# A change to a kernel

A Trainium2 kernel in Tile. Each change is traced through the code before it is run; then its result is given, and at the end why.

## The inputs

From the reference program:

~~~python
D_MODEL = 1024
BATCH = 1
SEQ = 512
DEPTH = 2
EPS = 1e-6
DA_HEADS = 8
DA_QK_DIM = 64
DA_V_DIM = 2 * DA_QK_DIM
DA_WIDTH = DA_HEADS * DA_V_DIM
Q_BLOCK = 128
ML_HEADS = 4
ML_QK_DIM = 128
ML_V_DIM = 256
ML_WIDTH = ML_HEADS * ML_V_DIM
ML_CHUNK = 128
CONV_WIDTH = 4
SG_GROUPS = 8
SG_CHUNK = 128
SG_WIDTH = 2 * D_MODEL
SG_GROUP_DIM = SG_WIDTH // SG_GROUPS
EVEN_SIZES = (
    DA_HEADS * 2 * DA_QK_DIM,
    DA_HEADS * 2 * DA_QK_DIM,
    DA_WIDTH,
    DA_WIDTH,
    2 * ML_HEADS * ML_QK_DIM,
    ML_WIDTH,
    ML_HEADS,
    ML_HEADS,
    ML_WIDTH,
    ML_WIDTH,
)
EVEN_IN = sum(EVEN_SIZES)
ODD_SIZES = (SG_WIDTH, SG_WIDTH, SG_WIDTH)
ODD_IN = sum(ODD_SIZES)
DEPTH_2 = 1
N_META = 16
CONV_WIDTH_2 = 3
D_CONV = D_MODEL
CONV_GROUPS = 16
SB_HEAD_DIM = 64
SB_HEADS = 16
D_ATTN = SB_HEADS * SB_HEAD_DIM
N_BRANCH = 2
D_IN = 3 * D_CONV + 3 * D_ATTN + N_BRANCH * D_MODEL
D_FF = 2816
RMS_EPS = 1e-6
_drawn_inputs = setup_inputs
def setup_inputs(seed=0):
    out = dict(first_inputs(seed))
    for name, value in second_inputs(seed + 1).items():
        if name != "x":
            out[name + "_2"] = value
    return out
def setup_inputs(seed=0):
    import zlib
    import numpy as np
    out = dict(_drawn_inputs(seed))
    spreads = {}
    factors = {'l0_b_igate': 64.0,
     'l0_conv_b': 3.16,
     'l0_lambda_q2': 5.565,
     'l0_lambda_k2': 27.493,
     'b_gate_2': 8.0,
     'l0_lambda_q1': 64.0,
     'l0_lambda_k1': 64.0}
    for name, (base, spread) in spreads.items():
        noise = np.random.default_rng([zlib.crc32(name.encode()), seed]).standard_normal(out[name].shape)
        drawn = base * np.exp(spread * noise) if base else spread * noise
        out[name] = __import__('jax').numpy.asarray(drawn.astype(out[name].dtype))
    for name, factor in factors.items():
        out[name] = (out[name] * factor).astype(out[name].dtype)
    return out
~~~

## The kernel

This version passes the check below. Parts that the changes do not touch are left out, as marked.

~~~python
from contextlib import ExitStack
import concourse.bass as bass
import concourse.tile as tile
from concourse import mybir
from concourse._compat import with_exitstack
F32 = mybir.dt.float32
F32R = mybir.dt.float32r
BF16 = mybir.dt.bfloat16
AF = mybir.ActivationFunctionType
ALU = mybir.AluOpType
AX = mybir.AxisListType
PSUM = bass.MemoryType.PSUM
EPS = 1e-6
MARK = lambda n: None
NEG = -1.0e30
SET_LN_EXP = 6
SET_GELU = 11
SET_SIGMOID = 2
NBANK = {"mm": 3, "at": 5}
D = 1024
S = 512
KT = 8
META = 16
L2 = 528
Q0 = 12
NQ = 516
HQ = 258
FF = 2816
@with_exitstack
def kernel_body(ctx: ExitStack, tc: tile.TileContext, a, out):
    nc = tc.nc
    V, A, G, T = nc.vector, nc.scalar, nc.gpsimd, nc.tensor
    pp = ctx.enter_context(tc.tile_pool(name="pp", bufs=1, space=PSUM))
    dr = ctx.enter_context(tc.tile_pool(name="dr", bufs=1, space=bass.MemoryType.DRAM))
    const = ctx.enter_context(tc.tile_pool(name="const", bufs=1))
    xsp = ctx.enter_context(tc.tile_pool(name="xsp", bufs=18))
    wrp = ctx.enter_context(tc.tile_pool(name="wrp", bufs=3))
    wsp = ctx.enter_context(tc.tile_pool(name="wsp", bufs=3))
    nrm = ctx.enter_context(tc.tile_pool(name="nrm", bufs=1))
    def load_set(set_id):
        ins = mybir.InstLoadActFuncSet(
            name=nc.get_next_instruction_name(), act_func_set_id=set_id,
            engine=mybir.EngineType.Activation, ins=[], outs=[])
        tc.keep_in_program_order(A.add_instruction(ins))
    def pst(tag, n=512, name="ps"):
        return pp.tile([128, n], F32, tag=tag, name=name, bufs=NBANK[tag])
    def split(src, hi, lo):
        A.copy(hi, src)
        V.tensor_tensor(lo, src, hi.bitcast(F32), op=ALU.subtract)
    def split_scaled(src, sc, hi, lo):
        A.activation(hi, src, AF.Copy, scale=sc)
        V.scalar_tensor_tensor(lo, src, sc, hi.bitcast(F32), op0=ALU.mult, op1=ALU.subtract)
    def load_w(w, k0, nk, c0, ncol):
        raw = wrp.tile([128, nk, ncol], F32, tag="wraw", name="wraw")
        nc.sync.dma_start(raw, w[k0 * 128:(k0 + nk) * 128, c0:c0 + ncol].rearrange("(k p) c -> p k c", p=128))
        return raw
    def split_w(raw, pool=None, tag=""):
        pool = pool or wsp
        sh = list(raw.shape)
        hi = pool.tile(sh, F32R, tag="whi" + tag, name="whi")
        lo = pool.tile(sh, F32R, tag="wlo" + tag, name="wlo")
        split(raw, hi, lo)
        return hi, lo
    def mm3(ps, ah, al, bh, bl, first, last, **kw):
        T.matmul(ps, lhsT=ah, rhs=bh, start=first, stop=False, **kw)
        T.matmul(ps, lhsT=ah, rhs=bl, start=False, stop=False, **kw)
        T.matmul(ps, lhsT=al, rhs=bh, start=False, stop=last, **kw)
    def w_cols(w, c0, n):
        for c in range(c0, c0 + n, 128):
            yield split_w(load_w(w, 0, KT, c, 128))
    def proj(wt, xs, c0, n):
        ps = pst("mm", n)
        wh, wl = wt
        for k in range(KT):
            mm3(ps, wh[:, k, :], wl[:, k, :], xs[k][0][:, c0:c0 + n], xs[k][1][:, c0:c0 + n], k == 0, k == KT - 1)
        return ps
    def ctile(shape, dt=F32, name="c"):
        return const.tile(shape, dt, tag=name, name=name)
    MARK('init')
    load_set(SET_LN_EXP)
    ones = ctile([128, 128], name="ones")
    G.memset(ones, 1.0)
    ident = ctile([128, 128], name="ident")
    G.affine_select(ident, ones, pattern=[[1, 128]], compare_op=ALU.is_equal, fill=0.0, base=0, channel_multiplier=-1)
    identb = ctile([128, 128], BF16, name="identb")
    A.copy(identb, ident)
    epsc = ctile([128, 1], name="epsc")
    G.memset(epsc, EPS)
    onesr = ctile([128, 128], F32R, name="onesr")
    A.copy(onesr, ones)
    def mask(name, n, base, cm, step, op, fill):
        m = ctile([128, n], BF16, name=name)
        with tc.tile_pool(name="scr_" + name, bufs=1) as scr:
            f = scr.tile([128, n], F32, name="f")
            G.memset(f, 0.0)
            G.affine_select(f, f, pattern=[[step, n]], compare_op=op, fill=fill, base=base, channel_multiplier=cm)
            A.copy(m, f)
        return m
    m_qs = mask("m_qs", 128, 0, 1, -1, ALU.is_ge, NEG)
    m_sq = mask("m_sq", 128, 0, 1, -1, ALU.is_gt, NEG)
    m_mt = mask("m_mt", META, Q0, 1, -1, ALU.is_gt, NEG)
# ... lines 102 to 109 left out
    def pv(name, i):
        c = col0[name] + i
        return pcol[:, c:c + 1]
    hd = dr.tile([KT, 128, L2], F32, name="hd")
    h = [None] * KT
    def new_h(pool):
        for i in range(KT):
            h[i] = pool.tile([128, L2], F32, tag=f"h{i}", name=f"h{i}")
    def load_h(pool, c0, n):
        new_h(pool)
        for i in range(KT):
            G.dma_start(h[i][:, c0:c0 + n], hd[i][:, c0:c0 + n])
    def save_h(i, c0, n):
        G.dma_start(hd[i][:, c0:c0 + n], h[i][:, c0:c0 + n])
    def new_xs():
        return (xsp.tile([128, L2], F32R, tag="xs", name="xh"), xsp.tile([128, L2], F32R, tag="xs", name="xl"))
    def make_xs(i, gname, c0, n, st):
        xh, xl = new_xs()
        hs = h[i][:, c0:c0 + n]
        split_scaled(hs, pv(gname, i), xh[:, :n], xl[:, :n])
        if i == 0:
            st["acc"] = nrm.tile([128, L2], F32, tag="acc", name="acc")
            G.tensor_tensor(st["acc"][:, :n], hs, hs, op=ALU.mult)
        else:
            sq = nrm.tile([128, L2], F32, tag="sq", name="sq", bufs=2)
            A.activation(sq[:, :n], hs, AF.Square)
            G.tensor_tensor(st["acc"][:, :n], st["acc"][:, :n], sq[:, :n], op=ALU.add)
        return xh, xl
    def rsqrt_rows(ps, dst, width):
        A.activation(dst, ps, AF.Ln, scale=1.0 / width, bias=epsc[:, 0:1])
        A.activation(dst, dst, AF.Exp, scale=-0.5)
    def stats_bc(acc, n, width):
        r = nrm.tile([128, L2], F32, tag="rbc", name="rbc")
        step = n if n <= 512 else n // 2
        for o in range(0, n, step):
            ps = pst("at", step, "ps_st")
            T.matmul(ps, lhsT=ones, rhs=acc[:, o:o + step], start=True, stop=True)
            rsqrt_rows(ps, r[:, o:o + step], width)
        return r
    def stats_tok(acc, width):
        ps = pst("at", 4, "ps_rt")
        for t in range(4):
            T.matmul(ps[:, t:t + 1], lhsT=acc[:, t * 128:(t + 1) * 128], rhs=ones[:, 0:1], start=True, stop=True)
        r = nrm.tile([128, 4], F32, tag="rtok", name="rtok")
        rsqrt_rows(ps, r, width)
        return r
    def sigmoid_exp(d, pool, tag, bufs, n):
        s = pool.tile([128, n], F32, tag=tag, name="sg", bufs=bufs)
        V.tensor_scalar(s, d, -80.0, None, op0=ALU.max)
        A.activation(s, s, AF.Exp, scale=-1.0)
        A.activation(s, s, AF.Ln, bias=1.0)
        A.activation(s, s, AF.Exp, scale=-1.0)
        return s
    def post_norm(yo, acc, c0, n, gname, nxt):
        r = stats_bc(acc, n, D)
        for i in range(KT):
            V.scalar_tensor_tensor(yo[i][:, :n], yo[i][:, :n], pv(gname, i), r[:, :n], op0=ALU.mult, op1=ALU.mult)
            V.tensor_tensor(h[i][:, c0:c0 + n], h[i][:, c0:c0 + n], yo[i][:, :n], op=ALU.add)
            nxt(i)
    def evac_y(ps_list, i, st, yt=None):
        if yt is None:
            yt = xsp.tile([128, L2], F32, tag="xs", name="yo")
        o = 0
        if i == 0:
            st["acc"] = nrm.tile([128, L2], F32, tag="acc", name="acc2")
        for ps in ps_list:
            m = ps.shape[-1]
            A.copy(yt[:, o:o + m], ps)
            if i == 0:
                A.activation(st["acc"][:, o:o + m], ps, AF.Square)
            else:
                sq = nrm.tile([128, L2], F32, tag="sq", name="sq", bufs=2)
                A.activation(sq[:, :m], ps, AF.Square)
                V.tensor_tensor(st["acc"][:, o:o + m], st["acc"][:, o:o + m], sq[:, :m], op=ALU.add)
            o += m
        return yt
    def out_proj(w, nk, y, st):
        yo = []
        for tags in (("at",) * 4, ("mm", "mm", "mm", "at")):
# ... lines 189 to 202 left out
    st = {}
    with tc.tile_pool(name="start", bufs=1) as sp:
        xt = []
        for t in range(4):
            x_t = sp.tile([128, D], F32, tag=f"xt{t}", name=f"xt{t}")
            nc.sync.dma_start(x_t, a["x"][0, t * 128:(t + 1) * 128, :])
            xt.append(x_t)
        prow = [sp.tile([128, 128], F32, tag=f"prow{i}", name=f"prow{i}") for i in range(2)]
# ... lines 211 to 233 left out
        xs = []
# ... lines 235 to 241 left out
        mt = sp.tile([META, D], F32, tag="meta", name="mt")
        A.dma_start(mt, a["meta_tokens_2"])
        psm = pp.tile([128, KT, META], F32, tag="at", name="ps_m", bufs=5)
# ... lines 245 to 249 left out
        lam4 = sp.tile([1, 4, 64], F32, tag="lam4", name="lam4")
        for i, nm in enumerate(("l0_lambda_q1", "l0_lambda_q2", "l0_lambda_k1", "l0_lambda_k2")):
            A.dma_start(lam4[:, i, :], a[nm].rearrange("(o c) -> o c", o=1))
        lam2 = sp.tile([1, 2, 64], F32, tag="lam2", name="lam2")
        V.tensor_tensor(lam2, lam4[:, 0:2, :], lam4[:, 2:4, :], op=ALU.mult)
        lamr = sp.tile([1, 4], F32, tag="lamr", name="lamr")
# ... lines 256 to 259 left out
        ps = pst("at", 4, "ps_lam")
# ... lines 261 to 271 left out
        rt = stats_tok(st["acc"], D)
    def tok_proj(w, c0, xs):
        halves = [split_w(load_w(w, k, 4, c0, 256)) for k in (0, 4)]
        for t in range(4):
            ps = pst("mm", 256, "ps_v")
            for k in range(KT):
                wh, wl = halves[k // 4]
                c = slice(t * 128, (t + 1) * 128)
                mm3(ps, xs[k][0][:, c], xs[k][1][:, c], wh[:, k % 4, :], wl[:, k % 4, :], k == 0, k == KT - 1)
            yield t, ps
    w = a["l0_w_in"]
    with ExitStack() as l0:
        yp = l0.enter_context(tc.tile_pool(name="y0", bufs=1))
        y = [yp.tile([128, S], F32, tag=f"y{i}", name=f"y{i}") for i in range(16)]
        with tc.tile_pool(name="l0", bufs=1) as lp:
            def lt(tag, bufs=1, n=S, dt=F32, p=128, name=None):
                return lp.tile([p, n] if isinstance(n, int) else [p] + list(n), dt, tag=tag, name=name or tag, bufs=bufs)
            def v_proj(c0):
                vh = lt("vh", 2, (4, 256), F32R)
                vl = lt("vl", 2, (4, 256), F32R)
                for t, ps in tok_proj(w, c0, xs):
                    split_scaled(ps, rt[:, t:t + 1], vh[:, t, :], vl[:, t, :])
                return vh, vl
            def silu_gate(ps):
                z = lt("t", 2)
                V.tensor_tensor(z, ps, rb, op=ALU.mult)
                sg = sigmoid_exp(z, lp, "sg", 3, S)
                G.tensor_tensor(sg, sg, z, op=ALU.mult)
                return sg
# ... lines 301 to 352 left out
            V.tensor_copy(acol, ps)
            def row_bc(src, hd_, masked=False):
                ps = pst("at", S, "ps_bc")
                T.matmul(ps, lhsT=sel[:, hd_, :], rhs=src, start=True, stop=not masked)
                if masked:
                    T.matmul(ps, lhsT=identb, rhs=m_st.rearrange("p a b -> p (a b)"), start=False, stop=True)
                return ps
            def qk_proj(c0, ti, nm):
                ps = proj(next(w_cols(w, c0, 128)), xs, 0, S)
                t_ = lt("t", 2)
# ... lines 363 to 519 left out
        with tc.tile_pool(name="h1", bufs=1) as hp:
# ... lines 521 to 525 left out
            def nxt(i):
                xs.append(make_xs(i, "l1_pre_g", META, S, st2))
                save_h(i, META, S)
# ... lines 529 to 532 left out
    rt = stats_tok(st2["acc"], D)
    load_set(SET_GELU)
    with ExitStack() as l1:
        yp = l1.enter_context(tc.tile_pool(name="y1", bufs=1))
        y = [yp.tile([128, S], F32, tag=f"y{i}", name=f"y{i}") for i in range(16)]
        with tc.tile_pool(name="l1", bufs=1) as lp:
            def lt(tag, bufs=1, n=S, dt=F32, p=128, name=None):
                return lp.tile([p, n] if isinstance(n, int) else [p] + list(n), dt, tag=tag, name=name or tag, bufs=bufs)
# ... lines 541 to 562 left out
            for g in range(8):
# ... lines 564 to 591 left out
                for m in range(2):
# ... lines 593 to 595 left out
                    A.activation(th, z, AF.Tanh, scale=0.5)
                    V.scalar_tensor_tensor(th, th, 1.0, z, op0=ALU.add, op1=ALU.mult)
                    V.scalar_tensor_tensor(y[2 * g + m], th, 0.5, vs[m], op0=ALU.mult, op1=ALU.mult)
        MARK('L1out')
        with tc.tile_pool(name="h2", bufs=1) as hp:
            load_h(hp, 0, L2)
            st = {}
            yo = out_proj(a["l1_w_out"], 16, y, st)
            load_set(SET_LN_EXP)
            st2 = {}
            xs = []
            def nxt(i):
                xs.append(make_xs(i, "g_pre_mix_2", 0, L2, st2))
                save_h(i, 0, L2)
            post_norm(yo, st["acc"], META, S, "l1_post_g", nxt)
    w = a["w_in_2"][0]
    with ExitStack() as b2:
        my = b2.enter_context(tc.tile_pool(name="my", bufs=1))
        rb = stats_bc(st2["acc"], L2, D)
        load_set(SET_SIGMOID)
        def proj2(wt, xs, c0, hn):
            return [proj(wt, xs, c0, hn), proj(wt, xs, c0 + hn, hn)]
        def evac_r(pss, c0, hn, dst):
            for i, ps in enumerate(pss):
                V.tensor_tensor(dst[:, i * hn:(i + 1) * hn], ps, rb[:, c0 + i * hn:c0 + (i + 1) * hn], op=ALU.mult)
        def yot():
            return [my.tile([128, NQ], F32R, tag="yo", name="yo", bufs=16) for _ in range(2)]
        part = [my.tile([128, NQ], F32, tag=f"part{i}", name=f"part{i}") for i in range(KT)]
        mx = tc.alloc_tile_pool(name="mx", bufs=1)
        def mt_(tag, bufs=1, n=NQ, dt=F32, p=128):
            return mx.tile([p, n] if isinstance(n, int) else [p] + list(n), dt, tag=tag, name=tag, bufs=bufs)
        MARK('MXconv')
        yc = []
        bw, cw, hw = (w_cols(w, o, D) for o in (0, 1024, 2048))
        for m in range(KT):
            cc = mt_("t1", 2, L2)[:, :NQ]
            evac_r(proj2(next(cw), xs, Q0, HQ), Q0, HQ, cc)
            hc = mt_("t2", 2)
            evac_r(proj2(next(hw), xs, Q0, HQ), Q0, HQ, hc)
            G.tensor_tensor(cc, cc, hc, op=ALU.mult)
            V.tensor_scalar(hc, cc, pv("conv_w_mix_2", 16 + m), None, op0=ALU.mult)
            for tp in (1, 2):
                V.scalar_tensor_tensor(hc[:, tp:], cc[:, :NQ - tp], pv("conv_w_mix_2", (2 - tp) * 8 + m), hc[:, tp:],
                                       op0=ALU.mult, op1=ALU.add)
            bt = mt_("t3", 1, L2)[:, :NQ]
            evac_r(proj2(next(bw), xs, Q0, HQ), Q0, HQ, bt)
            V.tensor_tensor(bt, bt, hc, op=ALU.mult)
            yh, yl = yot()
            split(bt, yh, yl)
            yc.append((yh, yl))
        def gated(gate_c0, bi, wp, src, emit):
            gw = w_cols(w, gate_c0, D)
            pw = w_cols(wp, 0, D)
            for m in range(KT):
                gt = mt_("t1", 2, L2)[:, :NQ]
                evac_r(proj2(next(gw), xs, Q0, HQ), Q0, HQ, gt)
                A.activation(gt, gt, AF.Sigmoid, bias=pv("b_gate_2", bi * 8 + m))
                emit(m, proj2(next(pw), src, 0, HQ), gt)
        def emit_conv(m, pss, sg):
            for i, ps in enumerate(pss):
                V.tensor_tensor(part[m][:, i * HQ:(i + 1) * HQ], ps, sg[:, i * HQ:(i + 1) * HQ], op=ALU.mult)
        MARK('MXpc')
        gated(6144, 0, a["w_proj_conv_2"][0], yc, emit_conv)
        MARK('MXatt')
        vbuf = []
        for i in range(2):
            t4 = [mt_(f"v{i}{p}", 1, (4, 256), F32R) for p in "hl"]
            t1 = [mt_(f"vm{i}{p}", 1, 256, F32R, META) for p in "hl"]
            for x_ in t4 + t1:
                G.memset(x_.bitcast(F32), 0.0)
            vbuf.append((t4, t1))
        ot = []
        kw, vw, qw = (w_cols(w, o, D) for o in (4096, 5120, 3072))
        for m in range(KT):
            kt = mt_("t1", 2, L2)
            evac_r(proj2(next(kw), xs, 0, 264), 0, 264, kt)
            kh, kl = mt_("kh", 2, L2, F32R), mt_("kl", 2, L2, F32R)
            split(kt, kh, kl)
            qt = mt_("t2", 2)
            evac_r(proj2(next(qw), xs, Q0, HQ), Q0, HQ, qt)
            qh, ql = mt_("qh", 2, NQ, F32R), mt_("ql", 2, NQ, F32R)
            split_scaled(qt, 0.125, qh, ql)
            vt = mt_("t3", 1, L2)
            evac_r(proj2(next(vw), xs, 0, 264), 0, 264, vt)
            (vh, vl), (vmh, vml) = vbuf[m % 2]
            ps = pst("at", S, "ps_vt").rearrange("p (a b) -> p a b", a=4)
            for b in range(4):
                T.transpose(ps[:, b, :], vt[:, META + b * 128:META + (b + 1) * 128], ident)
            pm = pst("at", 128, "ps_vm")
            T.transpose(pm[:META, :], vt[:, :META], ident)
            for hh in range(2):
                sc = slice(hh * 64, hh * 64 + 64)
                dc = slice(hh * 192, hh * 192 + 64)
                split(ps[:, :, sc], vh[:, :, dc], vl[:, :, dc])
                split(pm[:META, sc], vmh[:, dc], vml[:, dc])
            po = pst("at", S, "ps_o")
            first = True
            amts = []
            for hh in range(2):
                pr = slice(64 * hh, 64 * hh + 64)
                vc = slice(hh * 128, hh * 128 + 128)
                pa = pst("at", S, "ps_am")
                for qb in range(4):
                    n = 128 * (qb + 1)
                    nk = META + n
                    qs = slice(4 + 128 * qb, 4 + n)
                    ps = pst("at", S, "ps_z")
                    fc = mt_("fc", 3, 530)
                    bt = mt_("bt", 3, L2)
                    if nk <= S:
                        parts = [(ps, 0, nk)]
                    else:
                        parts = [(pst("at", META, "ps_zm"), 0, META), (ps, META, n)]
                    for p_, k0, kn in parts:
                        has_diag = k0 + kn == nk
                        mm3(p_[:, :kn], qh[pr, qs], ql[pr, qs], kh[pr, k0:k0 + kn], kl[pr, k0:k0 + kn], True, not has_diag)
                        if has_diag:
                            T.matmul(p_[:, kn - 128:kn], lhsT=identb, rhs=m_sq, start=False, stop=True)
                        A.activation(fc[:, k0:k0 + kn], p_[:, :kn], AF.Sigmoid, scale=-1.0)
                        A.activation(bt[:, k0:k0 + kn], p_[:, :kn], AF.Sigmoid)
                    G.memset(fc[:, nk:nk + 1], 1.0)
                    V.tensor_tensor_scan(out=fc[:, nk - 1::-1], data0=fc[:, nk - 1::-1], data1=fc[:, nk - 1::-1],
                                         initial=1.0, op0=ALU.mult, op1=ALU.bypass)
                    V.tensor_tensor(bt[:, :nk], bt[:, :nk], fc[:, 1:nk + 1], op=ALU.mult)
                    pt = pst("at", S, "ps_aT")
                    for s in range(qb + 1):
                        T.transpose(pt[:, s * 128:(s + 1) * 128], bt[:, META + s * 128:META + (s + 1) * 128], ident)
                    T.transpose(pa[:META, qb * 128:n], bt[:, :META], ident)
                    ah, al = mt_("ah", 2, S, F32R), mt_("al", 2, S, F32R)
                    split(pt[:, :n], ah[:, :n], al[:, :n])
                    for s in range(qb + 1):
                        ss = slice(s * 128, (s + 1) * 128)
                        mm3(po[:, qb * 128:n], vh[:, s, vc], vl[:, s, vc], ah[:, ss], al[:, ss], first, False,
                            skip_group_check=True)
                        first = False
                amh, aml = mt_("amh", 1, S, F32R, META), mt_("aml", 1, S, F32R, META)
                split(pa[:META, :], amh, aml)
                mm3(po, vmh[:, vc], vml[:, vc], amh, aml, False, hh == 1, skip_group_check=True)
            fm, bm = mt_("fm", 1, (2, META + 1)), mt_("bm", 1, (2, META))
            G.memset(fm[:, :, META:META + 1], 1.0)
            for hh in range(2):
                pr = slice(64 * hh, 64 * hh + 64)
                zm = pst("at", META, "ps_zq")
                mm3(zm, qh[pr, 0:128], ql[pr, 0:128], kh[pr, :META], kl[pr, :META], True, False)
                T.matmul(zm, lhsT=identb, rhs=m_mt, start=False, stop=True)
                A.activation(fm[:, hh, :META], zm, AF.Sigmoid, scale=-1.0)
                A.activation(bm[:, hh, :], zm, AF.Sigmoid)
            for hh in range(2):
                V.tensor_tensor_scan(out=fm[:, hh, META - 1::-1], data0=fm[:, hh, META - 1::-1],
                                     data1=fm[:, hh, META - 1::-1], initial=1.0, op0=ALU.mult, op1=ALU.bypass)
            V.tensor_tensor(bm, bm, fm[:, :, 1:], op=ALU.mult)
            pa = pst("at", 8, "ps_aq")
            for hh in range(2):
                T.transpose(pa[:META, hh * 4:hh * 4 + 4], bm[0:4, hh, :], ident[0:4, 0:4])
            aqh, aql = mt_("aqh", 1, 8, F32R, META), mt_("aql", 1, 8, F32R, META)
            split(pa[:META, :], aqh, aql)
            pq = pst("at", 4, "ps_oq")
            for hh in range(2):
                vc = slice(hh * 128, hh * 128 + 128)
                mm3(pq, vmh[:, vc], vml[:, vc], aqh[:, hh * 4:hh * 4 + 4], aql[:, hh * 4:hh * 4 + 4], hh == 0, hh == 1)
            oh, ol = yot()
            split(pq, oh[:, :4], ol[:, :4])
            split(po, oh[:, 4:], ol[:, 4:])
            ot.append((oh, ol))
        def emit_attn(m, pss, sg):
            for i, ps in enumerate(pss):
                s_ = slice(i * HQ, (i + 1) * HQ)
                V.tensor_tensor(sg[:, s_], ps, sg[:, s_], op=ALU.mult)
            G.tensor_tensor(part[m], part[m], sg, op=ALU.add)
        MARK('MXpa')
        gated(7168, 1, a["w_proj_attn_2"][0], ot, emit_attn)
        MARK('MXout')
        mg = []
        for m in range(KT):
            xh, xl = new_xs()
            split(part[m], xh[:, :NQ], xl[:, :NQ])
            mg.append((xh, xl))
        st = {}
        yo = []
        load_set(SET_LN_EXP)
        mx.release()
        mx_h = b2.enter_context(tc.tile_pool(name="h3", bufs=1))
        load_h(mx_h, Q0, NQ)
        ow = w_cols(a["w_out_2"][0], 0, D)
        for m in range(KT):
            yo.append(evac_y(proj2(next(ow), mg, 0, HQ), m, st, part[m]))
        st2 = {}
        xs = []
        def nxt(i):
            xs.append(make_xs(i, "g_pre_ffn_2", Q0, NQ, st2))
            save_h(i, Q0, NQ)
        post_norm(yo, st["acc"], Q0, NQ, "g_post_mix_2", nxt)
        rb = stats_bc(st2["acc"], NQ, D)
    MARK('FFup')
    load_set(SET_GELU)
    with ExitStack() as ff:
        fp = ff.enter_context(tc.tile_pool(name="fp", bufs=2))
        act = [fp.tile([128, S], F32, tag=f"act{i}", name=f"act{i}", bufs=1) for i in range(22)]
        gpb = fp.tile([128, D], F32, tag="gpb", name="gpb", bufs=1)
        wu = a["w_up_gate_2"][0]
        uw, gw = w_cols(wu, 0, FF), w_cols(wu, FF, FF)
        for m in range(22):
            wt = next(uw)
            u = fp.tile([128, NQ], F32, tag="u", name="u")
            for i in range(2):
                ps = proj(wt, xs, i * HQ, HQ)
                V.tensor_tensor(u[:, i * HQ:(i + 1) * HQ], ps, rb[:, i * HQ:(i + 1) * HQ], op=ALU.mult)
            cv = fp.tile([128, S], F32, tag="cv", name="cv")
# ... lines 804 to 811 left out
        ht = [fp.tile([128, D], F32, tag=f"ht{t}", name=f"ht{t}", bufs=1) for t in range(4)]
        for i in range(KT):
            hl = fp.tile([128, S], F32, tag="hl", name="hl")
# ... lines 815 to 820 left out
        for i in range(2):
            grow = nrm.tile([128, L2], F32, tag="sq", name="grow", bufs=2)
# ... lines 823 to 830 left out
        pss = [[pst(next(tags), S, "ps_d") for _ in range(2)] for _ in range(4)]
        def down(k, t, ah, al, wh, wl):
            for i in range(2):
                cs = slice(i * 512, (i + 1) * 512)
                mm3(pss[t][i], ah[:, t * 128:(t + 1) * 128], al[:, t * 128:(t + 1) * 128], wh[:, cs], wl[:, cs],
                    k == 0, k == 21)
        held = []
# ... lines 838 to 847 left out
        for t in range(4):
            for k, *ops in held:
                down(k, t, *ops)
            sq = nrm.tile([128, L2], F32, tag="sq", name="sq", bufs=2)[:, :S]
            ss = fp.tile([128, 3], F32, tag="ss", name="ss")
# ... lines 853 to 856 left out
            for i in range(2):
                cs = slice(i * 512, (i + 1) * 512)
                o_ = fp.tile([128, S], F32, tag="u", name="o_")
# ... lines 860 to 862 left out
_INS = [
# ... lines 864 to 869 left out
def kernel(**inputs):
# ... lines 871 to 875 left out
    for name in _INS:
        arr = _np.ascontiguousarray(inputs[name])
        arrays[f"in_{name}_dram"] = arr
        aps[name] = nc.dram_tensor(f"in_{name}_dram", arr.shape, mybir.dt.from_np(arr.dtype), kind="ExternalInput").ap()
    out = nc.dram_tensor("out_0_dram", (1, S, D), F32, kind="ExternalOutput").ap()
# ... lines 881 to 885 left out
~~~

## The check

Each version is built for the chip and then run in the instruction-level simulator with its race detector on. The run must end, and the outputs must be finite and agree with the reference within bounds. A version can fail by a data race, a semaphore race, a deadlock, NaN or inf, wrong values, a read of memory that it has not written, or a refusal by the build. The simulator fills memory that was never written with NaN and refuses most reads of bytes that still belong to an earlier tile. Tile gives a tile its slot at its first write; tiles of one tag take their slots in the order in which the code first writes them, while other ready work may be reordered; a deadlock over slots is found when the kernel is built. The race detector takes semaphore waits and drains, with what follows from them, as order. Queue order serves between TensorE's matmuls and transposes, except in the row-tile case below; on another engine it does not order a compute instruction's write after an earlier compute instruction's read, whatever the distance. It also counts as data races, when nothing orders them, two engines on one PSUM bank and 32-partition quadrant, reads included; two matmuls from different row tiles of one tiling mode into one bank and quadrant; and two Pool instructions in which different Q7 cores both read or both write the same 16 partitions, the cores being counted from each operand's start partition. A wait on an engine's compute instruction covers its earlier compute instructions. Most reads of SBUF or PSUM bytes last written under another tensor's name are refused, padding included.

## Change 1, to the kernel above

~~~diff
--- before.py
+++ after.py
@@ -97,8 +97,6 @@
             A.copy(m, f)
         return m
     m_qs = mask("m_qs", 128, 0, 1, -1, ALU.is_ge, NEG)
-    m_sq = mask("m_sq", 128, 0, 1, -1, ALU.is_gt, NEG)
-    m_mt = mask("m_mt", META, Q0, 1, -1, ALU.is_gt, NEG)
     vecs = [
         ("l0_pre_g", 8), ("l0_conv_w", 32), ("l0_conv_b", 8), ("l0_da_head_g", 1), ("l0_ml_head_g", 2),
         ("l0_post_g", 8), ("l1_pre_g", 8), ("l1_sg_norm_g", 16), ("l1_post_g", 8), ("g_pre_mix_2", 8),
@@ -136,7 +134,7 @@
             G.tensor_tensor(st["acc"][:, :n], st["acc"][:, :n], sq[:, :n], op=ALU.add)
         return xh, xl
     def rsqrt_rows(ps, dst, width):
-        A.activation(dst, ps, AF.Ln, scale=1.0 / width, bias=epsc[:, 0:1])
+        A.activation(dst, ps, AF.Ln, scale=1.0 / width, bias=epsc[:ps.shape[0], 0:1])
         A.activation(dst, dst, AF.Exp, scale=-0.5)
     def stats_bc(acc, n, width):
         r = nrm.tile([128, L2], F32, tag="rbc", name="rbc")
@@ -612,158 +610,273 @@
     with ExitStack() as b2:
         my = b2.enter_context(tc.tile_pool(name="my", bufs=1))
         rb = stats_bc(st2["acc"], L2, D)
-        load_set(SET_SIGMOID)
         def proj2(wt, xs, c0, hn):
             return [proj(wt, xs, c0, hn), proj(wt, xs, c0 + hn, hn)]
         def evac_r(pss, c0, hn, dst):
             for i, ps in enumerate(pss):
                 V.tensor_tensor(dst[:, i * hn:(i + 1) * hn], ps, rb[:, c0 + i * hn:c0 + (i + 1) * hn], op=ALU.mult)
-        def yot():
-            return [my.tile([128, NQ], F32R, tag="yo", name="yo", bufs=16) for _ in range(2)]
-        part = [my.tile([128, NQ], F32, tag=f"part{i}", name=f"part{i}") for i in range(KT)]
+        def tt(tag, bufs):
+            return my.tile([128, L2], F32, tag=tag, name=tag, bufs=bufs)
+        MARK('MXatt')
+        of = [my.tile([128, NQ], F32, tag=f"of{i}", name=f"of{i}") for i in range(KT)]
+        mx = tc.alloc_tile_pool(name="mxa", bufs=1)
+        def mt_(tag, bufs=1, n=S, dt=F32, p=128):
+            return mx.tile([p, n] if isinstance(n, int) else [p] + list(n), dt, tag=tag, name=tag, bufs=bufs)
+        MR = 48
+        xsm = [mt_("xm" + p, 1, (KT, MR), F32R) for p in "hl"]
+        accm = mt_("accm", 1, MR)
+        for x_ in xsm:
+            G.memset(x_.bitcast(F32), 0.0)
+        G.memset(accm, 1.0)
+        for r in (0, 32):
+            G.tensor_copy(accm[:, r:r + META], st2["acc"][:, :META])
+            for i in range(KT):
+                for x_, y_ in zip(xsm, xs[i]):
+                    G.tensor_copy(x_[:, i, r:r + META], y_[:, :META].bitcast(F32))
+        rt = stats_tok(st2["acc"][:, META:], D)
+        ps = pst("at", 1, "ps_rm")
+        T.matmul(ps[:MR, :], lhsT=accm, rhs=ones[:, 0:1], start=True, stop=True)
+        rtm = mt_("rtm", 1, 1)
+        rsqrt_rows(ps[:MR, :], rtm[:MR, :], D)
+        tri = mt_("tri", 1, 128, F32R)
+        triq = mt_("triq", 1, MR, F32R, MR)
+        nones = mt_("nones", 1, 128, F32R)
+        sums = [mt_(f"sums{hh}", 1, MR, F32R) for hh in range(2)]
+        m_st = mt_("m_st", 1, 128, BF16)
+        m_qm = mt_("m_qm", 1, (KT, 4), BF16, MR)
+        f = mt_("e", 4)
+        G.memset(f[:, :256], -1.0)
+        A.copy(nones, f[:, :128])
+        G.affine_select(f[:, 128:256], f[:, :128], pattern=[[-1, 128]], compare_op=ALU.is_ge, fill=0.0, base=0,
+                        channel_multiplier=1)
+        A.copy(tri, f[:, 128:256])
+        G.memset(triq.bitcast(F32), 0.0)
+        for r in (0, 32):
+            A.copy(triq[r:r + META, r:r + META], f[0:META, 128:128 + META])
+        for hh, x_ in enumerate(sums):
+            G.memset(x_.bitcast(F32), 0.0)
+            A.copy(x_[:, 32 * hh:32 * hh + META], f[:, :META])
+        G.memset(f[:, 256:512], 0.0)
+        G.affine_select(f[:, 256:384], f[:, 256:384], pattern=[[1, 128]], compare_op=ALU.is_gt, fill=NEG, base=0,
+                        channel_multiplier=-1)
+        A.copy(m_st, f[:, 256:384])
+        fq = f[:, 384:416].rearrange("p (a b) -> p a b", a=KT)
+        G.affine_select(fq, fq, pattern=[[0, KT], [1, 4]], compare_op=ALU.is_gt, fill=NEG, base=Q0,
+                        channel_multiplier=-1)
+        A.copy(m_qm[:32], fq[:32])
+        A.copy(m_qm[32:], fq[:META])
+        vbuf = [[mt_(f"v{i}{p}", 1, (4, 256), F32R) for p in "hl"] for i in range(3)]
+        vm = [mt_(f"vm{p}", 1, 1024, F32R, MR) for p in "hl"]
+        km = [mt_(f"km{p}", 1, (KT, MR), F32R) for p in "hl"]
+        q4 = [mt_(f"q4{p}", 1, (KT, 4), F32R) for p in "hl"]
+        k2 = [[mt_(f"k2{i}{p}", 1, 128, F32R) for p in "hl"] for i in range(2)]
+        for x_ in [x_ for v_ in vbuf + k2 for x_ in v_] + vm + km:
+            G.memset(x_.bitcast(F32), 0.0)
+        def values(g):
+            ws = [split_w(load_w(w, k, 4, 5120 + 256 * g, 256)) for k in (0, 4)]
+            for t in range(5):
+                ps = pst("mm", 256, "ps_v")
+                mr = 128 if t < 4 else MR
+                for k in range(KT):
+                    wh, wl = ws[k // 4]
+                    if t < 4:
+                        c = slice(META + t * 128, META + (t + 1) * 128)
+                        xh, xl = (x_[:, c] for x_ in xs[k])
+                    else:
+                        xh, xl = (x_[:, k, :] for x_ in xsm)
+                    mm3(ps[:mr], xh, xl, wh[:, k % 4, :], wl[:, k % 4, :], k == 0, k == KT - 1)
+                if t < 4:
+                    for j in range(2):
+                        vh, vl = (x_[:, t, :].rearrange("p (b d) -> p b d", b=2)[:, :, :64]
+                                  for x_ in vbuf[(2 * g + j) % 3])
+                        split_scaled(ps[:, 128 * j:128 * j + 128].rearrange("p (b d) -> p b d", b=2),
+                                     rt[:, t:t + 1], vh, vl)
+                else:
+                    for hh in range(2):
+                        r = slice(32 * hh, 32 * hh + META)
+                        vh, vl = (x_[r, 256 * g:256 * (g + 1)].rearrange("p (a b d) -> p a b d", a=2, b=2)[:, :, hh, :]
+                                  for x_ in vm)
+                        split_scaled(ps[r, :].rearrange("p (a b d) -> p a b d", a=2, b=2)[:, :, hh, :],
+                                     rtm[r, :], vh, vl)
+        kw = dict(skip_group_check=True)
+        def soft(ps, p=128, n=S):
+            V.tensor_scalar(ps, ps, 80.0, None, op0=ALU.min)
+            e = mt_("e", 4)[:p, :n]
+            A.activation(e, ps, AF.Exp)
+            A.activation(e, e, AF.Ln, bias=1.0)
+            eh, el = mt_("eh", 4, S, F32R)[:p, :n], mt_("el", 4, S, F32R)[:p, :n]
+            V.tensor_copy(eh, e)
+            V.tensor_tensor(el, e, eh.bitcast(F32), op=ALU.subtract)
+            return e, eh, el
+        def weights(ps, p=128, n=S):
+            a_ = mt_("e", 4)[:p, :n]
+            A.activation(a_, ps, AF.Exp)
+            ah, al = mt_("ah", 2, S, F32R)[:p, :n], mt_("al", 2, S, F32R)[:p, :n]
+            split(a_, ah, al)
+            return ah, al
+        def minus(ps, m_, sp, c0, n):
+            for x_ in sp:
+                T.matmul(ps, lhsT=m_, rhs=x_[:, c0:c0 + n], start=False, stop=False, **kw)
+        kw_, qw_ = (w_cols(w, o, D) for o in (4096, 3072))
+        for m in range(KT):
+            kt = tt("t1", 2)
+            evac_r(proj2(next(kw_), xs, 0, 264), 0, 264, kt)
+            kh, kl = mt_("kh", 2, L2, F32R), mt_("kl", 2, L2, F32R)
+            split(kt, kh, kl)
+            qt = tt("t2", 2)[:, :NQ]
+            evac_r(proj2(next(qw_), xs, Q0, HQ), Q0, HQ, qt)
+            qh, ql = mt_("qh", 2, NQ, F32R), mt_("ql", 2, NQ, F32R)
+            split_scaled(qt, 0.125, qh, ql)
+            if m % 2 == 0:
+                values(m // 2)
+            vh, vl = vbuf[m % 3]
+            for x_, y_ in zip(km, (kh, kl)):
+                for hh in range(2):
+                    r = slice(64 * hh, 64 * hh + 64)
+                    G.tensor_copy(x_[r, m, 32 * hh:32 * hh + META], y_[r, :META].bitcast(F32))
+            for x_, y_ in zip(k2[m % 2], (kh, kl)):
+                G.tensor_copy(x_[64:], y_[64:, META + 256:META + 384].bitcast(F32))
+            for x_, y_ in zip(q4, (qh, ql)):
+                G.tensor_copy(x_[:, m, :], y_[:, :4].bitcast(F32))
+            def scores(ps, hh, b, start):
+                pr = slice(64 * hh, 64 * hh + 64)
+                ks = slice(META + 128 * b, META + 128 * b + 128)
+                qs = slice(4 + 128 * b, NQ)
+                if hh == 1 and b == 2:
+                    mm3(ps, *k2[m % 2], qh[:, qs], ql[:, qs], start, False, **kw)
+                else:
+                    mm3(ps, kh[pr, ks], kl[pr, ks], qh[pr, qs], ql[pr, qs], start, False, **kw)
+                T.matmul(ps[:, :128], lhsT=identb, rhs=m_st, start=False, stop=True, **kw)
+            pb, pa = [], []
+            for hh in range(2):
+                ps = pst("at", S, "ps_z13")
+                scores(ps[:, 384:], hh, 3, True)
+                scores(ps[:, :384], hh, 1, False)
+                pb.append(ps)
+                if hh == 0:
+                    pc = pst("at", S, "ps_z2")
+                    scores(pc[:, :256], 0, 2, True)
+                    sb = [soft(ps)]
+            scores(pc[:, 256:], 1, 2, False)
+            sc = soft(pc)
+            sb.append(soft(pb[1]))
+            for hh in range(2):
+                ps = pst("at", S, "ps_z0")
+                scores(ps, hh, 0, True)
+                pa.append(ps)
+            pm = pst("at", S, "ps_zm")
+            mm3(pm[:MR], km[0][:, m, :], km[1][:, m, :], qh[:, 4:], ql[:, 4:], True, True, **kw)
+            _, emh, eml = soft(pm[:MR], MR)
+            minus(pm[:MR], triq, (emh, eml), 0, S)
+            po = None
+            def pv_(n0, a_, c0, hh, b):
+                vs = slice(64 * hh, 64 * hh + 128)
+                for l_, r_, first in ((vh, 0, po_first[0]), (vh, 1, False), (vl, 0, False)):
+                    T.matmul(po[:, n0:], lhsT=l_[:, b, vs], rhs=a_[r_][:, c0:c0 + S - n0], start=first, stop=False, **kw)
+                po_first[0] = False
+            po_first = [True]
+            g0 = []
+            for hh in range(2):
+                e, eh, el = sb[hh]
+                ps = pb[hh]
+                minus(ps[:, 384:], tri, (eh, el), 384, 128)
+                minus(ps[:, :384], tri, (eh, el), 0, 384)
+                minus(ps[:, 128:384], nones, sc[1:], 256 * hh, 256)
+                minus(ps[:, 256:384], nones, (eh, el), 384, 128)
+                minus(pc[:, 256 * hh:256 * hh + 256], tri, sc[1:], 256 * hh, 256)
+                minus(pc[:, 256 * hh + 128:256 * hh + 256], nones, (eh, el), 384, 128)
+                G.tensor_tensor(e[:, 128:384], e[:, 128:384], sc[0][:, 256 * hh:256 * hh + 256], op=ALU.add)
+                G.tensor_tensor(e[:, 256:384], e[:, 256:384], e[:, 384:], op=ALU.add)
+                gh, gl = mt_("gh", 1, S, F32R), mt_("gl", 1, S, F32R)
+                V.tensor_copy(gh[:, :384], e[:, :384])
+                V.tensor_tensor(gl[:, :384], e[:, :384], gh[:, :384].bitcast(F32), op=ALU.subtract)
+                e0, e0h, e0l = soft(pa[hh])
+                minus(pa[hh], tri, (e0h, e0l), 0, S)
+                minus(pa[hh][:, 128:], nones, (gh, gl), 0, 384)
+                G.tensor_tensor(e0[:, 128:], e0[:, 128:], e[:, :384], op=ALU.add)
+                gh, gl = mt_("gh", 1, S, F32R), mt_("gl", 1, S, F32R)
+                V.tensor_copy(gh, e0)
+                V.tensor_tensor(gl, e0, gh.bitcast(F32), op=ALU.subtract)
+                minus(pm[:MR], sums[hh], (gh, gl), 0, S)
+                ab = weights(ps)
+                if po is None:
+                    po = pst("at", S, "ps_o")
+                pv_(384, ab, 384, hh, 3)
+                pv_(128, ab, 0, hh, 1)
+                aa = weights(pa[hh])
+                pv_(0, aa, 0, hh, 0)
+            ac = weights(pc)
+            for hh in range(2):
+                pv_(256, ac, 256 * hh, hh, 2)
+            am = weights(pm[:MR], MR)
+            ms = slice(128 * m, 128 * m + 128)
+            mm3(po, vm[0][:, ms], vm[1][:, ms], *am, False, True, **kw)
+            A.copy(of[m][:, 4:], po)
+        pm = pst("at", 32, "ps_zq")
+        for m in range(KT):
+            c = slice(4 * m, 4 * m + 4)
+            mm3(pm[:MR, c], km[0][:, m, :], km[1][:, m, :], q4[0][:, m, :], q4[1][:, m, :], m == 0, False, **kw)
+        T.matmul(pm[:MR], lhsT=identb[:MR, :MR], rhs=m_qm.rearrange("p a b -> p (a b)"), start=False, stop=True, **kw)
+        _, emh, eml = soft(pm[:MR], MR, 32)
+        minus(pm[:MR], triq, (emh, eml), 0, 32)
+        ah, al = weights(pm[:MR], MR, 32)
+        po = pst("at", 32, "ps_oq")
+        for m in range(KT):
+            c = slice(4 * m, 4 * m + 4)
+            ms = slice(128 * m, 128 * m + 128)
+            mm3(po[:, c], vm[0][:, ms], vm[1][:, ms], ah[:, c], al[:, c], True, True)
+        for m in range(KT):
+            A.copy(of[m][:, :4], po[:, 4 * m:4 * m + 4])
+        mx.release()
         mx = tc.alloc_tile_pool(name="mx", bufs=1)
-        def mt_(tag, bufs=1, n=NQ, dt=F32, p=128):
-            return mx.tile([p, n] if isinstance(n, int) else [p] + list(n), dt, tag=tag, name=tag, bufs=bufs)
+        def yot(tag):
+            return [mx.tile([128, NQ], F32R, tag=tag, name=tag, bufs=16) for _ in range(2)]
+        part = [mx.tile([128, NQ], F32, tag=f"part{i}", name=f"part{i}") for i in range(KT)]
         MARK('MXconv')
         yc = []
         bw, cw, hw = (w_cols(w, o, D) for o in (0, 1024, 2048))
         for m in range(KT):
-            cc = mt_("t1", 2, L2)[:, :NQ]
+            cc = tt("t1", 2)[:, :NQ]
             evac_r(proj2(next(cw), xs, Q0, HQ), Q0, HQ, cc)
-            hc = mt_("t2", 2)
+            hc = tt("t2", 2)[:, :NQ]
             evac_r(proj2(next(hw), xs, Q0, HQ), Q0, HQ, hc)
             G.tensor_tensor(cc, cc, hc, op=ALU.mult)
             V.tensor_scalar(hc, cc, pv("conv_w_mix_2", 16 + m), None, op0=ALU.mult)
             for tp in (1, 2):
                 V.scalar_tensor_tensor(hc[:, tp:], cc[:, :NQ - tp], pv("conv_w_mix_2", (2 - tp) * 8 + m), hc[:, tp:],
                                        op0=ALU.mult, op1=ALU.add)
-            bt = mt_("t3", 1, L2)[:, :NQ]
+            bt = tt("t3", 1)[:, :NQ]
             evac_r(proj2(next(bw), xs, Q0, HQ), Q0, HQ, bt)
             V.tensor_tensor(bt, bt, hc, op=ALU.mult)
-            yh, yl = yot()
+            yh, yl = yot("yc")
             split(bt, yh, yl)
             yc.append((yh, yl))
+        ot = []
+        for m in range(KT):
+            oh, ol = yot("yo")
+            split(of[m], oh, ol)
+            ot.append((oh, ol))
         def gated(gate_c0, bi, wp, src, emit):
             gw = w_cols(w, gate_c0, D)
             pw = w_cols(wp, 0, D)
             for m in range(KT):
-                gt = mt_("t1", 2, L2)[:, :NQ]
+                gt = tt("t1", 2)[:, :NQ]
                 evac_r(proj2(next(gw), xs, Q0, HQ), Q0, HQ, gt)
                 A.activation(gt, gt, AF.Sigmoid, bias=pv("b_gate_2", bi * 8 + m))
                 emit(m, proj2(next(pw), src, 0, HQ), gt)
-        def emit_conv(m, pss, sg):
+        def emit_attn(m, pss, sg):
             for i, ps in enumerate(pss):
                 V.tensor_tensor(part[m][:, i * HQ:(i + 1) * HQ], ps, sg[:, i * HQ:(i + 1) * HQ], op=ALU.mult)
-        MARK('MXpc')
-        gated(6144, 0, a["w_proj_conv_2"][0], yc, emit_conv)
-        MARK('MXatt')
-        vbuf = []
-        for i in range(2):
-            t4 = [mt_(f"v{i}{p}", 1, (4, 256), F32R) for p in "hl"]
-            t1 = [mt_(f"vm{i}{p}", 1, 256, F32R, META) for p in "hl"]
-            for x_ in t4 + t1:
-                G.memset(x_.bitcast(F32), 0.0)
-            vbuf.append((t4, t1))
-        ot = []
-        kw, vw, qw = (w_cols(w, o, D) for o in (4096, 5120, 3072))
-        for m in range(KT):
-            kt = mt_("t1", 2, L2)
-            evac_r(proj2(next(kw), xs, 0, 264), 0, 264, kt)
-            kh, kl = mt_("kh", 2, L2, F32R), mt_("kl", 2, L2, F32R)
-            split(kt, kh, kl)
-            qt = mt_("t2", 2)
-            evac_r(proj2(next(qw), xs, Q0, HQ), Q0, HQ, qt)
-            qh, ql = mt_("qh", 2, NQ, F32R), mt_("ql", 2, NQ, F32R)
-            split_scaled(qt, 0.125, qh, ql)
-            vt = mt_("t3", 1, L2)
-            evac_r(proj2(next(vw), xs, 0, 264), 0, 264, vt)
-            (vh, vl), (vmh, vml) = vbuf[m % 2]
-            ps = pst("at", S, "ps_vt").rearrange("p (a b) -> p a b", a=4)
-            for b in range(4):
-                T.transpose(ps[:, b, :], vt[:, META + b * 128:META + (b + 1) * 128], ident)
-            pm = pst("at", 128, "ps_vm")
-            T.transpose(pm[:META, :], vt[:, :META], ident)
-            for hh in range(2):
-                sc = slice(hh * 64, hh * 64 + 64)
-                dc = slice(hh * 192, hh * 192 + 64)
-                split(ps[:, :, sc], vh[:, :, dc], vl[:, :, dc])
-                split(pm[:META, sc], vmh[:, dc], vml[:, dc])
-            po = pst("at", S, "ps_o")
-            first = True
-            amts = []
-            for hh in range(2):
-                pr = slice(64 * hh, 64 * hh + 64)
-                vc = slice(hh * 128, hh * 128 + 128)
-                pa = pst("at", S, "ps_am")
-                for qb in range(4):
-                    n = 128 * (qb + 1)
-                    nk = META + n
-                    qs = slice(4 + 128 * qb, 4 + n)
-                    ps = pst("at", S, "ps_z")
-                    fc = mt_("fc", 3, 530)
-                    bt = mt_("bt", 3, L2)
-                    if nk <= S:
-                        parts = [(ps, 0, nk)]
-                    else:
-                        parts = [(pst("at", META, "ps_zm"), 0, META), (ps, META, n)]
-                    for p_, k0, kn in parts:
-                        has_diag = k0 + kn == nk
-                        mm3(p_[:, :kn], qh[pr, qs], ql[pr, qs], kh[pr, k0:k0 + kn], kl[pr, k0:k0 + kn], True, not has_diag)
-                        if has_diag:
-                            T.matmul(p_[:, kn - 128:kn], lhsT=identb, rhs=m_sq, start=False, stop=True)
-                        A.activation(fc[:, k0:k0 + kn], p_[:, :kn], AF.Sigmoid, scale=-1.0)
-                        A.activation(bt[:, k0:k0 + kn], p_[:, :kn], AF.Sigmoid)
-                    G.memset(fc[:, nk:nk + 1], 1.0)
-                    V.tensor_tensor_scan(out=fc[:, nk - 1::-1], data0=fc[:, nk - 1::-1], data1=fc[:, nk - 1::-1],
-                                         initial=1.0, op0=ALU.mult, op1=ALU.bypass)
-                    V.tensor_tensor(bt[:, :nk], bt[:, :nk], fc[:, 1:nk + 1], op=ALU.mult)
-                    pt = pst("at", S, "ps_aT")
-                    for s in range(qb + 1):
-                        T.transpose(pt[:, s * 128:(s + 1) * 128], bt[:, META + s * 128:META + (s + 1) * 128], ident)
-                    T.transpose(pa[:META, qb * 128:n], bt[:, :META], ident)
-                    ah, al = mt_("ah", 2, S, F32R), mt_("al", 2, S, F32R)
-                    split(pt[:, :n], ah[:, :n], al[:, :n])
-                    for s in range(qb + 1):
-                        ss = slice(s * 128, (s + 1) * 128)
-                        mm3(po[:, qb * 128:n], vh[:, s, vc], vl[:, s, vc], ah[:, ss], al[:, ss], first, False,
-                            skip_group_check=True)
-                        first = False
-                amh, aml = mt_("amh", 1, S, F32R, META), mt_("aml", 1, S, F32R, META)
-                split(pa[:META, :], amh, aml)
-                mm3(po, vmh[:, vc], vml[:, vc], amh, aml, False, hh == 1, skip_group_check=True)
-            fm, bm = mt_("fm", 1, (2, META + 1)), mt_("bm", 1, (2, META))
-            G.memset(fm[:, :, META:META + 1], 1.0)
-            for hh in range(2):
-                pr = slice(64 * hh, 64 * hh + 64)
-                zm = pst("at", META, "ps_zq")
-                mm3(zm, qh[pr, 0:128], ql[pr, 0:128], kh[pr, :META], kl[pr, :META], True, False)
-                T.matmul(zm, lhsT=identb, rhs=m_mt, start=False, stop=True)
-                A.activation(fm[:, hh, :META], zm, AF.Sigmoid, scale=-1.0)
-                A.activation(bm[:, hh, :], zm, AF.Sigmoid)
-            for hh in range(2):
-                V.tensor_tensor_scan(out=fm[:, hh, META - 1::-1], data0=fm[:, hh, META - 1::-1],
-                                     data1=fm[:, hh, META - 1::-1], initial=1.0, op0=ALU.mult, op1=ALU.bypass)
-            V.tensor_tensor(bm, bm, fm[:, :, 1:], op=ALU.mult)
-            pa = pst("at", 8, "ps_aq")
-            for hh in range(2):
-                T.transpose(pa[:META, hh * 4:hh * 4 + 4], bm[0:4, hh, :], ident[0:4, 0:4])
-            aqh, aql = mt_("aqh", 1, 8, F32R, META), mt_("aql", 1, 8, F32R, META)
-            split(pa[:META, :], aqh, aql)
-            pq = pst("at", 4, "ps_oq")
-            for hh in range(2):
-                vc = slice(hh * 128, hh * 128 + 128)
-                mm3(pq, vmh[:, vc], vml[:, vc], aqh[:, hh * 4:hh * 4 + 4], aql[:, hh * 4:hh * 4 + 4], hh == 0, hh == 1)
-            oh, ol = yot()
-            split(pq, oh[:, :4], ol[:, :4])
-            split(po, oh[:, 4:], ol[:, 4:])
-            ot.append((oh, ol))
-        def emit_attn(m, pss, sg):
+        def emit_conv(m, pss, sg):
             for i, ps in enumerate(pss):
                 s_ = slice(i * HQ, (i + 1) * HQ)
                 V.tensor_tensor(sg[:, s_], ps, sg[:, s_], op=ALU.mult)
             G.tensor_tensor(part[m], part[m], sg, op=ALU.add)
+        load_set(SET_SIGMOID)
         MARK('MXpa')
         gated(7168, 1, a["w_proj_attn_2"][0], ot, emit_attn)
+        MARK('MXpc')
+        gated(6144, 0, a["w_proj_conv_2"][0], yc, emit_conv)
         MARK('MXout')
         mg = []
         for m in range(KT):
@@ -778,7 +891,7 @@
         load_h(mx_h, Q0, NQ)
         ow = w_cols(a["w_out_2"][0], 0, D)
         for m in range(KT):
-            yo.append(evac_y(proj2(next(ow), mg, 0, HQ), m, st, part[m]))
+            yo.append(evac_y(proj2(next(ow), mg, 0, HQ), m, st, of[m]))
         st2 = {}
         xs = []
         def nxt(i):
~~~

### Trace

1. Hunks in order.
- Hunk 1 removes the constants `m_sq` and `m_mt`; both users are removed too.
- Hunk 2 slices `epsc` to `ps.shape[0]` partitions.
- Hunk 3, first part: drops the early `load_set(SET_SIGMOID)`; adds `tt` and `of0..7` in pool `my`; adds pool `mxa` with `xsm`, `accm`, `tri`, `triq`, `nones`, `sums`, `m_st`, `m_qm`, `vbuf` (3), `vm`, `km`, `q4`, `k2` and tags `e`, `eh`, `el`, `ah`, `al`, `gh`, `gl`.
- Hunk 3, second part: a key-major attention on PSUM tags `at` (5 banks) and `mm` (3 banks).
- Hunk 3, third part: pool `mx` now holds `part`, `yc` (16), `yo` (16); the attention gate runs before the conv gate.
- Hunk 4 evacuates into `of[m]` in place of `part[m]`.

2. Slots of tag `at` in one trip, in write order: `pb[0]` (1), `pc` (2), `pb[1]` (3), `pa[0]` (4), `pa[1]` (5), `pm` (6), `po` (7). `NBANK = {"mm": 3, "at": 5}`, and `pst` passes `bufs=NBANK[tag]`. Does the sixth tile, `pm`, find a slot? It is first written by `mm3(pm[:MR], km[0][:, m, :], ...)`, after the five others, so one of those must be released first. A tile is released after its last accessor.

3. The last accessors for m = 0.
- `pb[0]`: `ab = weights(ps)` at hh = 0. Its inputs are `sb[0]`, `sc`, `tri` and `nones` through the `minus` calls. None needs `pm`. So `pb[0]` can finish and hand its bank to `pm`.
- `pa[0]`: `aa = weights(pa[hh])`. It needs `soft(pa[0])`, the first `gh`, and an `ah` slot. `ah` has 2 buffers; `ab` takes one and `aa` the other. The Exp that reads `pa[0]` needs only an `e` slot.
- On PSUM banks alone the cycle opens, provided the scheduler reorders. The SBUF tags written between those points decide it.

4. Tag `e`, `bufs=4`, in write order for m = 0.
- `f`: released once the constants are copied out.
- E1 from `sb = [soft(ps)]` (`pb[0]`), E2 from `sc = soft(pc)`, E3 from `soft(pb[1])`.
- E4 from `soft(pm[:MR], MR)`.
- E5 from `soft(pa[0])`, E6 the `a_` of `weights(pb[0])`, E7 the `a_` of `weights(pa[0])`.

Tiles of one tag are first written in code order. E4's first write is `A.activation(e, ps, AF.Exp)` reading `pm`. So E5, E6 and E7 cannot be written before `pm` has a bank and holds scores.

5. Following each of the five banks to its release.
- `pb[0]` is released by `A.activation(a_, ps, AF.Exp)` in `weights`, the first write of E6, which comes after E4.
- `pa[0]` needs E5 and E7, both after E4.
- `pb[1]` and `pa[1]` are last read by the `weights` calls of hh = 1, later tiles of `e` still.
- `pc` is last read by `ac = weights(pc)`, later again.

All five releases wait on E4, E4 waits on `pm`, and `pm` waits on one of the five releases. This corrects step 3: the bank of `pb[0]` does not come free. The cycle is closed in trip m = 0 on every schedule, and trips 4 and 7 have the same shape. The `mm` banks belong to another tag and give no relief. A slot deadlock is found at build.

6. Does the count of `e` slots add a second cycle? E1 lives until `G.tensor_tensor(e0[:, 128:], e0[:, 128:], e[:, :384], ...)`, E2 until hh = 1, E3 until hh = 1. E4 frees after its split. E5 takes that slot and, after `V.tensor_copy(gh, e0)` and the `gl` subtraction, frees with E1. This tag alone would turn over; the fault is its ordering against `at`.

7. Does the build refuse something before scheduling? SBUF per partition during `mxa`:
- `xsp` 18 × 2112 = 38016; `wrp` 3 × 4096 = 12288; `wsp` 6 × 4096 = 24576; `nrm` about 4 × 2112 = 8448.
- `my`: `of` 8 × 2064 = 16512; `t1`, `t2`, `t3` 5 × 2112 = 10560.
- `mxa`: `e`, `eh`, `el` 12 × 2048 = 24576; `ah`, `al` 8192; `gh`, `gl` 4096; `vbuf` 6 × 4096 = 24576; `vm` 8192; `km` 3072; `xsm` 3072; `kh`, `kl` 8448; `qh`, `ql` 8256; `k2` 2048; small tiles about 2500. Sum about 97000.
- Total about 207400 bytes plus `const`, against about 208 KiB = 212992. The printed constants come to 512 + 512 + 256 + 512 + 256 + 32 = 2080, giving about 209500. Further constants sit in the lines left out, and padding is not counted, so the total cannot be finished. The margin is near 3.5 KiB: a refusal for space is possible, not shown.

8. The `mx` phase: `yc` and `yo` 32 × 2064 = 66048, `part` 16512, sum 82560, below the 97000 of `mxa`. It fits if the attention phase does.

9. Operand legality.
- PSUM shapes are at most 512 fp32 columns. Partition starts are 0, 32 and 64.
- `A.copy(triq[32:48, 32:48], f[0:16, ...])` and `A.copy(m_qm[32:], fq[:META])` read from partition 0 and write from partition 32; whether the builder allows that shift on ScalarE, the Trainium skill does not say.
- `G.tensor_copy` writes float32r tiles from a float32 view, and `V.tensor_copy(eh, e)` writes float32r; the Trainium skill does not say whether these are refused.
- All GpSimd operands are in SBUF. `V.tensor_scalar(ps, ps, 80.0, ...)` has one PSUM tensor input and a 4-byte write, which is legal.
- `rsqrt_rows(ps[:MR, :], rtm[:MR, :], D)` now gets a 48-partition bias through hunk 2.

10. Row tiles in one bank. `pc` takes head 0 from partitions 0–63, and head 1 through `k2[m % 2]` with all 128 rows, rows 0–63 zeroed by the memset. So no two 64-row tiles at different positions share `pc`. `pb[hh]` and `pa[hh]` each take a single row range. That suspicion closes at `if hh == 1 and b == 2`.

11. Written-bits. `scores(ps[:, 384:], hh, 3, True)` clears the bank, and `scores(ps[:, :384], hh, 1, False)` overwrites on cleared columns, the idiom of the Trainium skill's "PSUM — Partial Sum Buffer". `po` starts at column 384, then 128 and 0 overwrite where clear and add where set. In `ps_oq` each m starts and finishes its group before the next clears bits, and the data stays.

12. First reads. `xsm`, `accm`, `triq`, `sums`, `vbuf`, `vm`, `km` and `k2` are memset before use. `q4[:, m, :]` is written for all eight m before `ps_zq`. `of[m]` is written at `[:, 4:]` and `[:, :4]`, then read whole. `vbuf` rotation: `values(1)` at m = 2 writes buffers 2 and 0, and buffer 0 was last read at m = 0. In hunk 4, `of[m]` outlives `mx.release()` since it lives in `my`.

13. Weighing. The cycle of steps 4 and 5 is certain from the printed lines: `pm` is the sixth live `at` tile with five banks, and the write order of tag `e` blocks every release. It should surface at build as a slot deadlock. A refusal for SBUF space (step 7) or for an operand (step 9) could come earlier, but neither follows from the printed lines. Races and numerical faults would never be reached. The forecast is a deadlock.

Verdict before the run: it deadlocks (chance of passing: 3 in 100).

### Result

The version deadlocked.

~~~text
DeadlockException: Deadlock detected!
Tile ps_zm_9922 (needed by I-9923, InstMatmult from kernel.py::65) is waiting for a slot of tag 'at' of pool 'pp' (bufs=5); all of that tag's slots are held by ps_z0_9912, ps_z0_9917, ps_z13_9861, ps_z13_9883, ps_z2_9870.
Tile qh_10545 (needed by I-10547, InstActivation from kernel.py::51) is waiting for a slot of tag 'qh' (without tag= or offset=, a tile's tag is its name) of pool 'mxa' (bufs=2); all of that tag's slots are held by qh_10197, qh_9692.
Tile whi_10994 (needed by I-10996, InstTensorCopy from kernel.py::48) is waiting for a slot of tag 'whi' (without tag= or offset=, a tile's tag is its name) of pool 'wsp' (bufs=3); all of that tag's slots are held by whi_10551, whi_10557, whi_10931.
Tile wraw_11402 (needed by I-11403, InstDMACopy from kernel.py::55) is waiting for a slot of tag 'wraw' (without tag= or offset=, a tile's tag is its name) of pool 'wrp' (bufs=3); all of that tag's slots are held by wraw_10992, wraw_11277, wraw_11340.
Tile ps_v_10648 (needed by I-10649, InstMatmult from kernel.py::65) is waiting for a slot of tag 'mm' of pool 'pp' (bufs=3); all of that tag's slots are held by ps_v_10561, ps_v_10590, ps_v_10619.
If the tiles on a line above must be live at the same time, raise bufs= for their tag or give some of them another tag.
  line 994, in kernel: with tile.TileContext(nc) as tc:
~~~

## Trying a fix

Step 5 of the trace found this. `ps_zm_9922` is `pm`, the sixth `at` tile against `bufs=5`; the holders `ps_z0_9912`, `ps_z0_9917`, `ps_z13_9861`, `ps_z13_9883` and `ps_z2_9870` are `pa`, `pb` and `pc`. The repair must give `pm` a bank outside `at`.

~~~diff
--- before.py
+++ after.py
@@ -765,5 +765,5 @@
                 scores(ps, hh, 0, True)
                 pa.append(ps)
-            pm = pst("at", S, "ps_zm")
+            pm = pst("mm", S, "ps_zm")
             mm3(pm[:MR], km[0][:, m, :], km[1][:, m, :], qh[:, 4:], ql[:, 4:], True, True, **kw)
             _, emh, eml = soft(pm[:MR], MR)
~~~

`pm` comes after its trip's `mm` tiles are evacuated, so it finds one of three banks. `po` is then the sixth `at` tile, written after `weights(pb[0])` frees a bank. Tags `e` and `eh` peak at four. PSUM stays at eight banks. Hidden risks: Pool copies starting at partition 64 beside others starting at 0, which use different Q7 cores, the SBUF total near its limit, and the untested operands. These keep the chance moderate. Chance of passing: 57 in 100.

The patched version passed the check.

The run confirms that `pm` on tag `mm` lets the version build and pass; it was not run on a chip. The patch cures the fault and keeps the attention rewrite. It gives up one `mm` bank from the first write of `pm` to `am`, so later projections overlap on two. "The repair must give `pm` a bank outside `at`" is too strong: by step 5, another tag for `a_` could also free `pb[0]`; no run shows that. No other place needs mending.

## Why change 1 failed

The deciding rule comes from the check: tiles of one tag are first written in code order. It ties tag `e` to tag `at`, because the Exp in `weights` that frees a bank writes an `e` tile later than the one that needs `pm`. The earlier kernel had no tag `e`: the Sigmoids that read each `ps_z` into `fc` and `bt` stand in the code before the first write of the next `ps_z`, so no bank of a `ps_z` waited on a later score tile.

On a chip. The build stops while the instructions are being ordered, so no program exists and nothing reaches a chip.

The trace in hindsight. Steps 4 and 5 decided it. Step 3 said `pb[0]` "can finish and hand its bank to `pm`", which is false; step 5 corrected it. Step 3 also said the Exp that reads `pa[0]` "needs only an `e` slot", which misses the same write order. Step 10 said `pb[hh]` and `pa[hh]` each take a single row range; that holds only for the 64-row score matmuls, since the mask and `minus` matmuls into those banks use all 128 rows. The sums of steps 7 and 8 recount as written (97028, 207428, 82560).

Step 7 rested on left-out constants and left space open. Step 9 left the ScalarE copies to partition 32 and the copies into float32r open. The patched version keeps all of those lines and every SBUF tile and passes, so neither space nor those operands are refused, and no race is reported for them. The trace named no second fault, and the run shows none.

To carry over. When a rewrite opens more tiles of one tag than its `bufs`, find the instruction that releases each holder. At least one of them must be able to run without the waiting tile. One that first writes a tile of another tag cannot, if an earlier tile of that tag is first written only after the waiting tile.
